# A change to a kernel

A Trainium2 kernel in raw Bass. Each change is traced through the code before it is run; then its result is given, and at the end why.

## The inputs

From the reference program:

~~~python
D_MODEL = 1024
BATCH = 1
SEQ = 1024
DEPTH = 1
GRID_W = 64
CTX_LEN = 256
A_HEAD_DIM = 64
A_HEADS = D_MODEL // A_HEAD_DIM
A_WIDTH = A_HEADS * A_HEAD_DIM
A_DECAY_LORA = 64
A_ICLR_LORA = 64
A_CONV = 3
R_QK_DIM = 256
R_HEADS = D_MODEL // R_QK_DIM
R_V_DIM = 2 * R_QK_DIM
R_QK_WIDTH = R_HEADS * R_QK_DIM
R_V_WIDTH = R_HEADS * R_V_DIM
R_CHUNK = 128
ROPE_BASE = 10000.0
NORM_EPS = 1e-6
A_GN_EPS = 64e-5
R_GN_EPS = 1e-5
L2_EPS = 1e-12
IN_SIZES = (3 * A_WIDTH, A_WIDTH, 2 * A_DECAY_LORA, 2 * A_ICLR_LORA,
            R_QK_WIDTH, R_QK_WIDTH, R_V_WIDTH, R_V_WIDTH, D_MODEL, D_MODEL)
N_IN = sum(IN_SIZES)
_first_inputs = first_inputs
_narrow_inputs = first_inputs
MIX_WIDTH = D_MODEL
ATTN_HEADS = 4
QK_HEAD_DIM = 64
V_HEAD_DIM = 2 * QK_HEAD_DIM
ATTN_WIDTH = ATTN_HEADS * V_HEAD_DIM
QK_WIDTH = ATTN_HEADS * 2 * QK_HEAD_DIM
ROT_DIM = QK_HEAD_DIM // 4
ROPE_THETA = 500000.0
QBLOCK = 128
RNN_WIDTH = MIX_WIDTH - ATTN_WIDTH
RNN_HEADS = 8
RNN_CONV_WIDTH = 4
def setup_inputs(seed=0):
    out = dict(first_inputs(seed))
    for name, value in second_inputs(seed + 1).items():
        if name != "x":
            out[name + "_2"] = value
    return out
def setup_inputs(seed=0):
    import zlib
    import numpy as np
    out = dict(_drawn_inputs(seed))
    spreads = {}
    factors = {}
    for name, (base, spread) in spreads.items():
        noise = np.random.default_rng([zlib.crc32(name.encode()), seed]).standard_normal(out[name].shape)
        drawn = base * np.exp(spread * noise) if base else spread * noise
        out[name] = jnp.asarray(drawn.astype(out[name].dtype))
    for name, factor in factors.items():
        out[name] = (out[name] * factor).astype(out[name].dtype)
    return out
~~~

## The kernel

This version passes the check below. Parts that the changes do not touch are left out, as marked.

~~~python
from contextlib import ExitStack
import numpy as np
import concourse.bass as bass
from concourse import mybir
F32 = mybir.dt.float32
F32R = mybir.dt.float32r
I32 = mybir.dt.int32
ALU = mybir.AluOpType
ACT = mybir.ActivationFunctionType
AX = mybir.AxisListType
P = 128
D = 1024
T = 1024
TC = 256
TA = T + TC
# ... lines 16 to 37 left out
    def done(self, ins):
        self.n += 1
        ins.then_inc(self.sem, 1)
        return ins
    def wait(self, back=0):
        self.eng.wait_ge(self.sem, self.it * self.per + (self.base + self.n - back))
def rep(ap, n):
    return ap.unsqueeze(1).to_broadcast([ap.shape[0], n, ap.shape[1]])
# ... lines 46 to 51 left out
class Ring:
    def __init__(self, nc, ctx):
        self.nc, self.uses = nc, 0
        sem = lambda n: ctx.enter_context(nc.semaphore(n))
# ... lines 56 to 68 left out
    def load(self, eng, src, i, per, l, split=False):
# ... lines 70 to 74 left out
        eng.dma_start(self.buf[:, b], src).then_inc(self.full[b], 16)
# ... lines 76 to 79 left out
    def split_hi(self, act, l):
# ... lines 81 to 83 left out
        self.nc.scalar.activation(self.hl[:, n % NBUF, 0], raw, ACT.Copy).then_inc(self.hi_done, 1)
# ... lines 85 to 89 left out
    def split_first(self, eng, scalar):
# ... lines 91 to 93 left out
        if scalar:
            self.landed(eng, 0, 0, 0)
            self.nc.scalar.activation(hi, raw, ACT.Copy).then_inc(self.hi_done, 1)
# ... lines 97 to 106 left out
def product3(nc, dst, a, b, start, stop, first=None):
    mm = nc.tensor.matmul(dst, a[0], b[0], start=start, stop=False)
    if first is not None:
        mm.then_inc(first, 1)
    nc.tensor.matmul(dst, a[0], b[1], start=False, stop=False)
    return nc.tensor.matmul(dst, a[1], b[0], start=False, stop=stop)
# ... lines 113 to 129 left out
def norm_inputs(nc, G, ring, xT, ada_w, w_first, u, uhl):
    MS, MT, CA, SP, SQ = 16, 24, 2 * HALF, TA // 2, TA // 4
    with ExitStack() as ctx:
        sb = lambda n, s: ctx.enter_context(nc.sbuf_tensor(n, s, F32))
        sem = lambda n: ctx.enter_context(nc.semaphore(n))
        par, ones, mod, eps, cst = G["par"], G["ones"], G["mod"], G["eps"], G["cst"]
        ident = cst[:, CST["ident"] * P:(CST["ident"] + 1) * P]
# ... lines 137 to 142 left out
        ps = ctx.enter_context(nc.psum_tensor("ps_norm", [P, 8, HALF], F32))
# ... lines 144 to 151 left out
        with nc.Block() as block:
            @block.sync
            def _(sp):
# ... lines 155 to 161 left out
                sp.dma_start(ident, G["cst_dram"][:, CST["ident"] * P:(CST["ident"] + 1) * P]).then_inc(ident_in, 16)
# ... lines 163 to 173 left out
            def _(act):
# ... lines 175 to 189 left out
                nc.scalar.activation(lines[0], ps[:, 4], ACT.Copy).then_inc(line_out, 1)
# ... lines 191 to 194 left out
                nc.scalar.activation(lines[1], ps[:, 5, 0:CH], ACT.Copy).then_inc(line_out, 1)
# ... lines 196 to 225 left out
            def _(dve):
# ... lines 227 to 239 left out
                def row(m0, tiles, bank, n):
# ... lines 241 to 261 left out
UNITS = [(i, part) for i in range(KT) for part in range(3)]
# ... lines 263 to 271 left out
def load_pair0(nc, sp, G, X):
    t, into = pair0(G), G["pre"]["b_in"]
    for x in range(2):
        sp.dma_start(t["K"][x], X["K"][0, x]).then_inc(into, 16)
        sp.dma_start(t["AC"][x], X["AR"][0, x, :, 8:10, 0]).then_inc(into, 16)
        sp.dma_start(t["B"][x], X["B"][0, x]).then_inc(into, 16)
    sp.dma_start(t["V"], X["V"][0]).then_inc(into, 16)
def project(nc, G, ring, u, uhl, w_in, w_rv, w_lora, proj, v_tok, X):
    COLS = [(0, HALF), (HALF, HALF), (2 * HALF, TC)]
    NB, NS = 6, 4
# ... lines 282 to 315 left out
    with ExitStack() as ctx:
        sb = lambda n, s: ctx.enter_context(nc.sbuf_tensor("pr_" + n, s, F32))
        sem = lambda n: ctx.enter_context(nc.semaphore("pr_" + n))
        par, epsv, cst = G["par"], G["eps"], G["cst"]
        K = lambda n: cst[:, CST[n] * P:(CST[n] + 1) * P]
        PC = lambda n, i: par[:, COL[n] + i:COL[n] + i + 1]
        ps = ctx.enter_context(nc.psum_tensor("pr_ps", [P, 8, HALF], F32))
# ... lines 323 to 326 left out
        AR = [area((5 + 2 * x) * HALF, 4, 2, P) for x in range(2)]
# ... lines 328 to 351 left out
        was = lambda e, eng, n, q: M[e].wait(eng, 0, f"{n}.{q}")
        did = lambda e, ins, n, q: M[e].done(ins, f"{n}.{q}")
        last = lambda n: "bonv" if UNITS[n][1] < 2 else "B1"
        x_units = lambda n: sum(UNITS[a][1] < 2 for a in range(n))
        with nc.Block() as block:
            @block.sync
            def _(sp):
# ... lines 359 to 368 left out
                def load_raw(n):
# ... lines 370 to 379 left out
                    src, dst, w = {0: (0, 1, w + 1), 1: (t0 - 1, 0, w + 1), 2: (t0, 1, w)}[part]
                    for q, e in enumerate("kvr" if part < 2 else "kv"):
                        sp.dma_start(raw[part][:, q, dst:dst + w], proj[tiles_of(i)[e], :, src:src + w]).then_inc(raw_in[part], 16)
# ... lines 383 to 386 left out
                def store_v(n):
# ... lines 388 to 390 left out
                    sp.dma_start(X["V"][i, :, t0:t0 + w], v_[:, 0:w]).then_inc(out_v, 16)
                def store_x(n, x):
# ... lines 393 to 395 left out
                    if part < 2:
                        sp.dma_start(X["AR"][i, x, :, t0 // P:(t0 + w) // P], AR[x][:]).then_inc(out_x[x], 16)
                    else:
                        sp.dma_start(X["AR"][i, x, :, t0 // P:(t0 + w) // P, 0], AR[x][:, 0:2, 0]).then_inc(out_x[x], 16)
                    sp.dma_start(X["B"][i, x, :, t0:t0 + w], cB[x][:, 0:w]).then_inc(out_x[x], 16)
                    sp.dma_start(X["K"][i, x, :, t0:t0 + w], mK[x][:, 0:w]).then_inc(out_x[x], 16)
                def store_bon(n):
# ... lines 403 to 405 left out
                    sp.dma_start(X["bonv"][i, :, t0:t0 + w], bon[:]).then_inc(out_bon, 16)
# ... lines 407 to 441 left out
            def _(pe):
                mmul = nc.tensor.matmul
                def dense(j):
# ... lines 445 to 447 left out
                    rows = slice(m * P, (m + 1) * P)
# ... lines 449 to 455 left out
                def opening():
                    for k in range(KT):
                        mdl.cut.wait(pe, k + 1 - KT)
                        for j in range(NB):
                            l, m, c, w = jobs[j]
                            rows = slice(m * P, (m + 1) * P)
# ... lines 462 to 472 left out
                def heads(bank, src, w):
                    return mmul(ps[:, bank, 0:w], K("heads64"), src[:, 0:w], start=True, stop=True)
# ... lines 475 to 509 left out
            def _(act):
                A = nc.scalar.activation
                def take(j):
# ... lines 513 to 516 left out
                    src = ps[:, j % NB, 0:w]
                    if kinds[j] == "lora":
                        A(lo[:, 0, c:c + w], src, ACT.Tanh).then_inc(taken[0], 1)
# ... lines 520 to 523 left out
                    if kinds[j] == "copy":
                        A(dst, src, ACT.Copy).then_inc(taken[0], 1)
                    else:
                        A(dst, src, ACT.Tanh, scale=0.5).then_inc(tanh, 1)
# ... lines 528 to 598 left out
            def _(dve):
                V = nc.vector
                def take(j):
# ... lines 602 to 605 left out
                    src = ps[:, j % NB, 0:w]
                    if kinds[j] == "lora":
                        V.tensor_copy(lo[:, 1, c:c + w], src).then_inc(taken[1], 1)
                        return
                    dst = stage[:, j % NS, 0:w]
                    if kinds[j] == "copy":
                        if j >= NS:
                            dve.wait_ge(stored[j % NS], stores(j % NS, j - NS))
                        V.tensor_copy(dst, src).then_inc(taken[1], 1)
                    else:
                        dve.wait_ge(tanh, gates[j])
                        if kinds[j] == "silu":
                            V.scalar_tensor_tensor(dst, dst, 1.0, src, ALU.add, ALU.mult).then_inc(taken[1], 1)
# ... lines 619 to 710 left out
                V.tensor_copy(by(chunk[:]), rep(K("chunk"), 4)).then_inc(der_ready, 1)
# ... lines 712 to 724 left out
class Marks:
    def __init__(self, nc, ctx, name, names):
        self.sem = ctx.enter_context(nc.semaphore(name)) if ctx is not None else nc.alloc_semaphore(name)
# ... lines 728 to 735 left out
    def done(self, ins, name):
        assert self.names[self.n % len(self.names)] == name, (self.names[self.n % len(self.names)], name)
        self.n += 1
        ins.then_inc(self.sem, 1)
    def wait(self, eng, i, name):
# ... lines 741 to 747 stand in the diff
         "after": f > p, "from": f >= p, "before": f < p, "upto": f <= p,
         "chunk": (f > 0) & (p >= 0),
# ... lines 750 to 756 stand in the diff
NT = TA // P
HP = D // P
PAIRS = [[8, 0, 2, 4, 6], [8, 6, 4, 2, 0]]
TILES = [[8, 9, 0, 1, 2, 3, 4, 5, 6, 7], [9, 8, 7, 6, 5, 4, 3, 2, 1, 0]]
LEVELS = 7
def rwkv(nc, G, proj, Xd, oa, v_tok, rope):
    with nc.cleanup_on_exit(), ExitStack() as ctx:
        sb = lambda n, s, d=F32: ctx.enter_context(nc.sbuf_tensor("b_" + n, s, d))
        sem = lambda n: nc.alloc_semaphore("b_" + n)
        cst, par = G["cst"], G["par"]
        K = lambda n: cst[:, CST[n] * P:(CST[n] + 1) * P]
        PC = lambda n, i: par[:, COL[n] + i:COL[n] + i + 1]
        AR = [[sb(f"AR{x}{b}", [P, 8, 2, P]) for x in range(2)] for b in range(2)]
        even = pair0(G)
        AC = [even["AC"], [sb(f"AC{x}", [P, 2, P])[:] for x in range(2)]]
        Bt = [even["B"], [sb(f"Bt{x}", [P, TA])[:] for x in range(2)]]
        Kt = [even["K"], [sb(f"Kt{x}", [P, TA])[:] for x in range(2)]]
        Vv = [even["V"], sb("V", [P, TA])[:]]
        o = [sb(f"o{b}", [P, T]) for b in range(2)]
        ga, bonv, osq = G["area"](7 * T, T), sb("bonv", [P, T]), sb("osq", [P, T])
        dmp = sb("dmp", [P, HP, 2, NT])
        two_sets = lambda n, shape: [[sb(f"{n}{x}{e}", shape) for e in range(2)] for x in range(2)]
        tri = two_sets("tri", [P, 4, P])
        MB = two_sets("MB", [P, 4, P + 64])
        MrkT = two_sets("MrkT", [P, 4, P])
# ... lines 782 to 790 stand in the diff
        MakT = [sb(f"MakT{x}", [P, 4, P]) for x in range(2)]
        C0 = [sb(f"C0{x}", [P, 4, P]) for x in range(2)]
        WN = [sb(f"WN{x}", [P, 4, 2, 64]) for x in range(2)]
        Wt, nY = [t[:, :, 0] for t in WN], [t[:, :, 1] for t in WN]
        GT = [sb(f"GT{x}", [P, 2, P]) for x in range(2)]
        QT = [sb(f"QT{x}", [P, 2, 64]) for x in range(2)]
        S = [sb(f"S{x}", [P, 2, 64]) for x in range(2)]
        ps = ctx.enter_context(nc.psum_tensor("b_ps", [P, 8, HALF], F32))
        bank = lambda x, b: ps[:, 4 * x + b]
# ... lines 800 to 815 stand in the diff
                    "act": ["C0"] + (["O"] if n in (1, 2) else []),
                    "dve": ["R", "W", "nY"] + (["GT"] if xs else []) + ["QT", "S0"] + (["S1"] if n < 4 else []) + (["O"] if n > 2 else [])}
        def marks(kind, names):
            return [{e: Marks(nc, None, f"b_{e}_{kind}{x}", sum(([f"{n}.{q}" for q in names(n)[e]] for n in range(5)), []))
                     for e in names(0)} for x in range(2)]
        F, L, B = marks("front", front_names), marks("level", level_names), marks("back", back_names)
# ... lines 822 to 827 left out
        set_up, s_zero = sem("set_up"), [sem("s_zero_fwd"), sem("s_zero_bwd")]
        UNITS_B = [(i, n) for i in range(HP) for n in range(5)]
        before = lambda i, n: (i, n - 1) if n else (i - 1, 4)
        after = lambda i, n: ((i, n + 1) if n < 4 else (i + 1, 0)) if (i, n) != UNITS_B[-1] else None
# ... lines 832 to 834 left out
        with nc.Block() as block:
            @block.sync
            def _(sp):
                def load(i):
# ... lines 839 to 842 left out
                    if i:
                        for x in range(2):
                            sp.dma_start(AC[b][x], Xd["AR"][i, x, :, 8:10, 0]).then_inc(data_in[b], 16)
                            sp.dma_start(Bt[b][x], Xd["B"][i, x]).then_inc(data_in[b], 16)
                            sp.dma_start(Kt[b][x], Xd["K"][i, x]).then_inc(data_in[b], 16)
# ... lines 848 to 876 left out
            @block.gpsimd
            def _(pool):
                tt, ts = nc.gpsimd.tensor_tensor, nc.gpsimd.tensor_scalar
                def front(i, n):
# ... lines 881 to 887 stand in the diff
                        F[x]["pool"].done(ts(Rr[x][:], AM[x][e][:].rearrange("p q a c -> p q (a c)"), 1.0, None, ALU.mult), f"{n}.AMr")
                def square(i):
                    t = o[i % 2]
                    dve_t.wait(pool, i, "omu")
                    pool_t.done(tt(osq[:], t[:], t[:], ALU.mult), "osq")
                def finish(i):
                    t = o[i % 2]
                    dve_t.wait(pool, i, "oaff")
                    pool.wait_ge(fin_in, 32 * i + 32)
# ... lines 897 to 903 stand in the diff
                        square(i - 1)
                    if n == 2 and i:
                        finish(i - 1)
                    if after(i, n):
                        front(*after(i, n))
            @block.scalar
            def _(act):
# ... lines 911 to 916 left out
                def keys_out(i, n, x):
                    e = par_of(i, n)
                    F[x]["pe"].wait(act, i, f"{n}.T1")
                    for c in range(2):
                        F[x]["act"].done(A(KV[x][e][:, c].rearrange("p (h t) c -> p h t c", h=2), by_head(bank(x, 1)[:, 256 * c:256 * c + 256]), ACT.Copy), f"{n}.{'KV'[c]}tok")
                def pairs_out(i, n, x):
                    e = par_of(i, n)
                    F[x]["pe"].wait(act, i, f"{n}.T0")
                    F[x]["act"].done(A(AM[x][e][:, :, 0].rearrange("p (h t) c -> p h t c", h=2), by_head(bank(x, 0)[:, 0:256]), ACT.Copy), f"{n}.Atok")
                    F[x]["act"].done(A(MB[x][e][:, :, P:P + 64].rearrange("p (h t) c -> p h t c", h=2), by_head(bank(x, 0)[:, 256:512]), ACT.Copy), f"{n}.Btok")
# ... lines 927 to 941 stand in the diff
                def out(i, n, x):
                    B[x]["pe"].wait(act, i, f"{n}.O1")
                    if i >= 2:
                        act.wait_ge(stored, 16 * (i - 1))
                    B[x]["act"].done(A(o[i % 2][:, at(x, n) * P:(at(x, n) + 2) * P], bank(x, 3)[:, 0:256], ACT.Copy), f"{n}.O")
# ... lines 947 to 977 left out
            def _(pe):
                mmul = nc.tensor.matmul
# ... lines 980 to 991 left out
                def turn_kv(i, n, x):
                    cols = lambda t: slice((at(x, n) + t) * P, (at(x, n) + t + 1) * P)
                    i_, n_ = before(i, n)
# ... lines 995 to 998 left out
                    if i_ >= 0:
                        L[x]["act"].wait(pe, i_, f"{n_}.X{last - 1}")
# ... lines 1001 to 1005 left out
                def turn_ab(i, n, x):
                    cols = lambda t: slice((at(x, n) + t) * P, (at(x, n) + t + 1) * P)
                    i_, n_ = before(i, n)
                    if i_ >= 0:
                        L[x]["dve"].wait(pe, i_, f"{n_}.G{last}")
# ... lines 1011 to 1024 left out
                def gram_b(i, n, x):
                    F[x]["act"].wait(pe, i, f"{n}.Btok")
                    F[x]["pe"].done(gram(i, n, x, Bt), f"{n}.gB")
                def gram_k(i, n, x):
                    F[x]["dve"].wait(pe, i, f"{n}.MrbT" if n else f"{n}.tri")
                    F[x]["pe"].done(gram(i, n, x, Kt), f"{n}.gK")
                def start(i, n, x):
                    e = par_of(i, n)
# ... lines 1033 to 1046 stand in the diff
                        F[x]["act"].wait(pe, i, f"{n}.AMv")
# ... lines 1048 to 1067 stand in the diff
                        if m > 1:
                            y_next(i, n, 1, m - 1)
                        g(i, n, 1, m)
                        if m < last:
# ... lines 1072 to 1080 left out
                def solve(i, n, x):
                    i_, n_ = before(i, n)
                    L[x]["act"].wait(pe, i, f"{n}.Y{last}")
                    F[x]["pool"].wait(pe, i, f"{n}.AMr")
                    if i_ >= 0:
                        if n_ == 0:
                            B[x]["dve"].wait(pe, i_, "0.QT")
                        else:
                            B[x]["act" if n_ <= 2 else "dve"].wait(pe, i_, f"{n_}.O")
# ... lines 1090 to 1098 left out
                def passing(i, n, x):
# ... lines 1100 to 1102 left out
                    for t in range(2):
                        for h in range(2):
                            q = 2 * h + t
                            mm = mmul(bank(x, 3)[64 * h:64 * h + 64, t * 192 + f0:(t + 1) * 192], Wt[x][:, q], MB[x][e][:, q, f0:192], start=True, stop=True)
                    B[x]["pe"].done(mm, f"{n}.GQ")
                half = lambda h: slice(64 * h, 64 * h + 64)
                tile = lambda n, x, k: TILES[x][2 * n + k] - at(x, n)
                passes = lambda n, k: not (n == 4 and k == 1)
                z_of = lambda n, x, k, h: bank(x, 2)[half(h), tile(n, x, k) * 64:tile(n, x, k) * 64 + 64]
                o_of = lambda n, x, k, h: bank(x, 3)[half(h), tile(n, x, k) * P:(tile(n, x, k) + 1) * P]
                def state_local(i, n, x, k):
                    e, t = par_of(i, n), tile(n, x, k)
# ... lines 1115 to 1120 stand in the diff
                        mmul(z_of(n, x, k, h), KV[x][e][:, 0, 2 * h + t], KV[x][e][:, 1, 2 * h + t], start=True, stop=False)
                    for h in range(2):
                        mmul(z_of(n, x, k, h), MB[x][e][:, 2 * h + t, P:P + 64], nY[x][:, 2 * h + t], start=False, stop=False)
                def out_local(i, n, x, k):
                    e, t = par_of(i, n), tile(n, x, k)
                    B[x]["dve"].wait(pe, i, f"{n}.QT")
                    for h in range(2):
                        mmul(o_of(n, x, k, h), KV[x][e][:, 1, 2 * h + t], MrkT[x][e][:, 2 * h + t], start=True, stop=False)
# ... lines 1129 to 1138 left out
                def out_carried(i, n, x, k):
                    s = (2 * n + k) % 2
                    if not passes(n, k):
                        B[x]["dve"].wait(pe, i, f"{n}.S0")
                    for h in range(2):
                        mm = mmul(o_of(n, x, k, h), S[x][half(h), s], GT[x][half(h), tile(n, x, k)], start=False, stop=True)
                    B[x]["pe"].done(mm, f"{n}.O{k}")
                def states(i, n, k):
                    for step, needed in ((state_local, passes(n, k)), (out_local, n), (state_carried, passes(n, k)), (out_carried, n)):
# ... lines 1148 to 1154 stand in the diff
                for i, n in UNITS_B:
                    nxt = after(i, n)
                    levels(i, n)
                    if nxt:
                        turn_kv(*nxt, 0)
                        turn_kv(*nxt, 1)
                    for x in range(2):
                        y_next(i, n, x, last)
# ... lines 1163 to 1184 left out
                variance(HP - 1)
            @block.vector
            def _(dve):
                V = nc.vector
# ... lines 1189 to 1200 stand in the diff
                        t = o[i % 2][:, h * HALF:(h + 1) * HALF]
                        dve_t.done(V.scalar_tensor_tensor(t, spare(h), -1.0 / 64, t, ALU.mult, ALU.add), name)
                def spread(i):
                    pe_t.wait(dve, i, "var")
                    for h, name in enumerate(("ovar0", "ovar")):
# ... lines 1206 to 1219 left out
                def masks_b(i, n, x):
                    e = par_of(i, n)
                    F[x]["pe"].wait(dve, i, f"{n}.gB")
                    F[x]["dve"].done(V.copy_predicated(tri[x][e][:], rep(strict[x].bitcast(I32), 4), two(x, 0)), f"{n}.tri")
                    if n:
                        F[x]["dve"].done(V.tensor_tensor(MB[x][e][:, :, 0:P], two(x, 1), rep(incl[x], 4), ALU.mult), f"{n}.MrbT")
                def masks_k(i, n, x):
                    e = par_of(i, n)
                    F[x]["pe"].wait(dve, i, f"{n}.gK")
                    F[x]["dve"].done(V.tensor_tensor(MakT[x][:], two(x, 0), rep(strict[x], 4), ALU.mult), f"{n}.MakT")
                    if n:
# ... lines 1231 to 1237 stand in the diff
                def refined(i, n, x):
                    B[x]["pe"].wait(dve, i, f"{n}.XR")
                    B[x]["dve"].done(V.tensor_tensor(Wt[x], C0[x][:, :, 0:64], heads(x, 3)[:, :, 0:64], ALU.add), f"{n}.W")
                    B[x]["dve"].done(V.scalar_tensor_tensor(nY[x], heads(x, 3)[:, :, 64:P], -1.0, C0[x][:, :, 64:P], ALU.mult, ALU.subtract), f"{n}.nY")
                def passed(i, n, x):
                    B[x]["pe"].wait(dve, i, f"{n}.GQ")
                    two_ = bank(x, 3)[:, 0:384].rearrange("p (t f) -> p t f", t=2)
# ... lines 1245 to 1313 left out
def rope_2d():
# ... lines 1315 to 1317 left out
    for a, pos in enumerate((np.repeat(np.arange(T // 64), 64), np.tile(np.arange(64), T // 64))):
# ... lines 1319 to 1322 left out
def retention(nc, G, ring, proj, v_tok, rope, oa, orr, w_next):
    NH = R_HEADS
    BWD = [9, 8, 7, 6, 5, 4, 3, 2, 1]
    with nc.cleanup_on_exit(), ExitStack() as ctx:
        sb = lambda n, s: ctx.enter_context(nc.sbuf_tensor("c_" + n, s, F32))
        sem = lambda n: nc.alloc_semaphore("c_" + n)
        cst, par, epsv = G["cst"], G["par"], G["eps"]
        K = lambda n: cst[:, CST[n] * P:(CST[n] + 1) * P]
# ... lines 1331 to 1347 left out
        ps = ctx.enter_context(nc.psum_tensor("c_ps", [P, 8, HALF], F32))
# ... lines 1349 to 1366 left out
        with nc.Block() as block:
            @block.sync
            def _(sp):
                def load(dst, src, into):
                    sp.dma_start(dst, src.rearrange("a p t -> p a t")).then_inc(into, 16)
# ... lines 1372 to 1428 left out
            def _(act):
# ... lines 1430 to 1432 left out
                for x, n in enumerate(("rest", "row")):
                    A(kd[:, x], lg[:, x], ACT.Exp, scale=K(n)[:, 0:1]).then_inc(col_ready, 1)
                    A(cd[:, x], lg[:, x], ACT.Exp, scale=float(P)).then_inc(col_ready, 1)
                for x, n in enumerate(("up", "down")):
                    for i in range(NH):
                        A(qd[:, x, i], K(n), ACT.Exp, scale=lg[:, x, i:i + 1]).then_inc(qd_ready, 1)
                for x, n in enumerate(("ahead", "behind")):
                    for i in range(NH):
                        A(decay[:, 4 * x + i], K(n), ACT.Exp, scale=lg[:, x, i:i + 1]).then_inc(ex_ready, 1)
                act.wait_ge(kd_ready, 1)
                act.wait_ge(eps_set, 1)
                def keys(i, g):
# ... lines 1445 to 1450 left out
                    A(two(KF), ps[:, 7], ACT.Copy, scale=kd[:, 0, i:i + 1]).then_inc(kd_done, 1)
                def late(i, t):
                    act.wait_ge(ob_done, ob_at(i, t))
                    A(ob[:, t], ps[:, 4 + t % 2], ACT.Copy).then_inc(ob_out, 1)
# ... lines 1455 to 1492 left out
            def _(pe):
                mmul = nc.tensor.matmul
# ... lines 1495 to 1503 left out
                            mm = nc.tensor.transpose(ps[:, 7, t * 256 + a * P:t * 256 + (a + 1) * P], k[i % 2][:, a, cols(2 * g + t)], K("ident"))
# ... lines 1505 to 1569 left out
                        mm = nc.tensor.transpose(ps[:, 6, f * P:(f + 1) * P], on[:, t % 2, f * P:(f + 1) * P], K("ident"))
# ... lines 1571 to 1598 left out
            def _(dve):
# ... lines 1600 to 1606 left out
                for x, n in enumerate(("from", "upto")):
                    part = decay[:, 4 * x:4 * x + 4]
                    V.scalar_tensor_tensor(part, part, 1.0 / 16, rep(K(n), NH), ALU.mult, ALU.mult).then_inc(dt_step, 1)
# ... lines 1610 to 1628 left out
                def weigh(Q, x, done, i, free):
# ... lines 1630 to 1633 left out
                    V.tensor_tensor(tiles(Q[:]), tiles(q[i % 2][:]), rep(qd[:, x, i], 16), ALU.mult).then_inc(done, 1)
# ... lines 1635 to 1719 left out
class Cut:
# ... lines 1721 to 1723 left out
    def hi(self, hl, k, src):
        self.nc.scalar.activation(hl[0][:, k], src, ACT.Copy).then_inc(self.hi_ready, 1)
    def lo(self, dve, hl, k, src, n=None):
        dve.wait_ge(self.hi_ready, self.base + (k if n is None else n) + 1)
        self.nc.vector.tensor_tensor(hl[1][:, k], src, hl[0][:, k].bitcast(F32), ALU.subtract).then_inc(self.lo_ready, 1)
    def wait(self, eng, tiles):
        eng.wait_ge(self.lo_ready, self.base + tiles)
HK = 4
# ... lines 1732 to 1748 left out
def mix(nc, G, ring, oa, orr, w_a, w_r, w_o, gates, xT, w2, w_v2, a1, qk, v, xg, x2, rope, table, mask, mask_dram):
    NB = 6
    MP, RP = 6, 8
    LAST = RP - 1
    with ExitStack() as ctx:
        sem = lambda n: ctx.enter_context(nc.semaphore(f"mx_{n}"))
        sb = lambda n, s, d=F32: ctx.enter_context(nc.sbuf_tensor(f"mx_{n}", s, d))
        par, mod, ones, epsv = G["par"], G["mod"], G["ones"], G["eps"]
        ident = G["cst"][:, CST["ident"] * P:(CST["ident"] + 1) * P]
# ... lines 1758 to 1781 left out
        ps = ctx.enter_context(nc.psum_tensor("mx_ps", [P, 8, HALF], F32))
# ... lines 1783 to 1789 left out
        with nc.Block() as block:
            @block.sync
            def _(sp):
                for p in range(RP):
                    if p < MP:
                        for k in range(HK):
# ... lines 1796 to 1798 left out
                            src = oa[n] if p < 2 else orr[n - 2 * HK]
                            if n >= 2:
                                sp.dma_start(raw[:, n % 2], src).then_inc(raw_in[n % 2], 16)
# ... lines 1802 to 1807 left out
            def _(pool):
# ... lines 1809 to 1817 left out
                for k in range(KT):
# ... lines 1819 to 1821 left out
                    for at in (0, 64):
                        for to in (0, 8):
                            pool.dma_start(swap[at + to:at + to + 8], qk[at + 8 - to:at + 16 - to, k]).then_inc(swapped, 16)
# ... lines 1825 to 1839 left out
            def _(act):
# ... lines 1841 to 1865 left out
                for m in range(KT):
# ... lines 1867 to 1869 left out
                    A(hp(0, m), other[:, m], ACT.Copy, scale=fw[:, m:m + 1]).then_inc(cut.hi_ready, 1)
# ... lines 1871 to 1876 left out
                A(sums, ps[:, 7], ACT.Copy).then_inc(root, 1)
# ... lines 1878 to 1917 left out
            def _(pe):
# ... lines 1919 to 1932 left out
                for p in range(RP):
                    hl = a[p % 2]
                    for g in range(2):
# ... lines 1936 to 1938 left out
                        if g == 0 and p == 0:
                            for k in range(HK):
                                cut.wait(pe, k + 1)
                                for j in range(NB):
                                    m, cols = j // 2, slice(j % 2 * HALF, (j % 2 + 1) * HALF)
                                    rows = slice(k * HALF + m * P, k * HALF + (m + 1) * P)
# ... lines 1945 to 1948 left out
                        for jj in range(NB if g == 0 and p == 0 else 0, 8):
# ... lines 1950 to 1952 left out
                            for k in range(HK):
                                rows = slice(k * HALF + m * P, k * HALF + (m + 1) * P)
# ... lines 1955 to 1959 left out
                for j in range(32):
                    if j % 4 == 0:
                        hi, lo = ring.split_ready(pe, 0, 0, 2 * RP + j // 4)
                    rows, cols = slice(j % 4 // 2 * P, j % 4 // 2 * P + P), slice(j % 2 * HALF, (j % 2 + 1) * HALF)
# ... lines 1964 to 1973 left out
                    if j in (1, 2):
                        pe.wait_ge(root, j)
                        for h in range(2):
                            rows = slice(64 * h, 64 * h + 64)
# ... lines 1978 to 1995 left out
                for c in range(2):
                    hi, lo = ring.split_ready(pe, 0, 0, 2 * RP + 8 + c)
                    for t in range(T // P):
                        j = 32 + 8 * c + t
                        bank_free(N1 + j)
                        rows = slice(t * P, (t + 1) * P)
# ... lines 2002 to 2114 left out
def attend(nc, G, ring, qk, v, mask, w_a, w_x, xr, gr, cat, w_next):
    LAM0 = 0.8 - 0.6
    with nc.cleanup_on_exit(), ExitStack() as ctx:
        sem = lambda m: nc.alloc_semaphore(f"at_{m}")
        sb = lambda n, s, d=F32: ctx.enter_context(nc.sbuf_tensor("at_" + n, s, d))
# ... lines 2120 to 2130 left out
        ra, ix, aa, a2, tt = (sb(n, [P, T]) for n in ("ra", "ix", "aa", "a2", "tt"))
        y = sb("y", [P, 2, T])
        hb, l0, l1 = sb("hb", [P, 4, RT]), sb("l0", [P, 2, RT]), sb("l1", [P, RT])
        ps = ctx.enter_context(nc.psum_tensor("at_ps", [P, 8, HALF], F32))
        par = G["par"]
        K = lambda n: G["cst"][:, CST[n] * P:(CST[n] + 1) * P]
# ... lines 2137 to 2146 left out
        S = ps[:, 0:4].rearrange("p (c b) f -> p c (b f)", c=2)
        TR = ps[:, 4:6].rearrange("p a f -> p (a f)")
        flat_at = lambda h, x: ps[:, 4 + x] if h + 1 == A_HEADS else ps[:, 1 + 2 * x]
        with nc.Block() as block:
# ... lines 2151 to 2168 left out
            def _(pe):
                pe.wait_ge(lstep, 1)
                nc.tensor.matmul(ps[:, 7, 0:2], K("heads64"), lp[:], start=True, stop=True).then_inc(lam_s, 1)
# ... lines 2172 to 2191 left out
                        mm = nc.tensor.transpose(TR[:, b * P:(b + 1) * P], p[:, n % 2, 0, b * P:(b + 1) * P], K("ident"))
# ... lines 2193 to 2220 left out
                        mm = nc.tensor.transpose(flat_at(h, t // 4)[:, t % 4 * P:(t % 4 + 1) * P], raw[:, h % 2, t], K("ident"))
# ... lines 2222 to 2352 left out
                V.tensor_copy(id_r[:], K("ident")).then_inc(rounded, 1)
# ... lines 2354 to 2469 left out
def out_up(nc, G, ring, cat, w_o, x2, w_up, w_down, xb, ff, out):
    NB, RP, DP = 6, 2, FT // HK
# ... lines 2472 to 2474 left out
    with ExitStack() as ctx:
        sem = lambda n: ctx.enter_context(nc.semaphore(f"ou_{n}"))
        sb = lambda n, s, d=F32: ctx.enter_context(nc.sbuf_tensor(f"ou_{n}", s, d))
        par, epsv = G["par"], G["eps"]
        ident = G["cst"][:, CST["ident"] * P:(CST["ident"] + 1) * P]
# ... lines 2480 to 2488 left out
        up_made, up_taken, padded, step, convolved, gelu, done = (
            sem(m) for m in ("up_made", "up_taken", "padded", "step", "convolved", "gelu", "done"))
        stored = [sem("stored0"), sem("stored1")]
        d_in, d_made, d_taken, d_stored = [sem("d_in0"), sem("d_in1")], sem("d_made"), sem("d_taken"), sem("d_stored")
        ps = ctx.enter_context(nc.psum_tensor("ou_ps", [P, 8, HALF], F32))
# ... lines 2494 to 2502 left out
        with nc.Block() as block:
# ... lines 2504 to 2550 left out
            def _(act):
# ... lines 2552 to 2556 left out
                for m in range(KT):
                    if m % 4 == 0:
                        ring.split_hi(act, m // 4 + 1)
                    if m % 2 == 0:
                        k = m // 2
                        src = source(act, HK + k)
# ... lines 2563 to 2612 left out
            def _(pe):
# ... lines 2614 to 2629 left out
                for p in range(RP):
                    for g in range(2):
# ... lines 2632 to 2634 left out
                        if g == 0 and p == 0:
                            for n, k in enumerate(ORDER):
                                cut.wait(pe, n + 1)
                                for j in range(NB):
                                    m, cols = j // 2, slice(j % 2 * HALF, (j % 2 + 1) * HALF)
                                    rows = slice(k * HALF + m * P, k * HALF + (m + 1) * P)
# ... lines 2641 to 2644 left out
                        for jj in range(8):
# ... lines 2646 to 2655 left out
                            for k in range(HK):
                                rows = slice(k * HALF + m * P, k * HALF + (m + 1) * P)
# ... lines 2658 to 2669 left out
                for l in range(FT):
                    hi, lo = ring.split_ready(pe, 0, 0, 2 * RP + l)
                    for m in range(2):
                        n = 2 * l + m
                        rows = slice(m * P, (m + 1) * P)
# ... lines 2675 to 2692 left out
                for p in range(DP):
                    hl = b[p % 2]
                    for g in range(2):
# ... lines 2696 to 2698 left out
                        if g == 0 and p == 0:
                            for k in range(HK):
                                cut.wait(pe, NS + k + 1)
                                for j in range(8):
# ... lines 2703 to 2705 left out
                                    rows = slice(k * HALF + m * P, k * HALF + (m + 1) * P)
# ... lines 2707 to 2711 left out
                        for jj in range(8):
# ... lines 2713 to 2715 left out
                            for k in range(HK):
                                rows = slice(k * HALF + m * P, k * HALF + (m + 1) * P)
# ... lines 2718 to 2721 left out
            def _(dve):
# ... lines 2723 to 2734 left out
                for p in range(RP):
                    for m in range(KT):
                        for h in range(2):
# ... lines 2738 to 2742 left out
                            src = ps[:, j % NB]
                            if p:
                                if m == 0 and h == 0:
                                    dve.wait_ge(r_ready, 1)
                                src = part
# ... lines 2748 to 2815 left out
def build(nc, din, out):
    with ExitStack() as ctx:
        sb = lambda n, s: ctx.enter_context(nc.sbuf_tensor(n, s, F32))
        G = {"par": sb("par", [P, N_PAR]), "ones": sb("ones", [P, P]), "mod": sb("mod", [P, 24, 2]),
             "eps": sb("eps", [P, 8]), "cst": sb("cst", [P, len(CST) * P]), "par_dram": din["par"], "cst_dram": din["cst"]}
        dram = lambda n, s: nc.dram_tensor(n, s, F32, kind=SCRATCH).ap()
# ... lines 2822 to 2825 left out
        X = {"AR": dram("ar", [KT, 2, P, TA // P, 2, P]), "B": dram("bt", [KT, 2, P, TA]), "K": dram("kt", [KT, 2, P, TA]),
# ... lines 2827 to 2865 left out
def layouts(z):
    def rows(a):
        a = np.asarray(a)
        return a.reshape(-1, P).T
# ... lines 2870 to 2927 left out
~~~

## The check

Each version is built for the chip and then run in the instruction-level simulator with its race detector on. The run must end, and the outputs must be finite and agree with the reference within bounds. A version can fail by a data race, a semaphore race, a deadlock, NaN or inf, wrong values, a read of memory that it has not written, or a refusal by the build. The simulator fills memory that was never written with NaN and refuses most reads of bytes that still belong to an earlier tile.

## Change 1, to the kernel above

~~~diff
--- before.py
+++ after.py
@@ -741,7 +741,7 @@
         eng.wait_ge(self.sem, i * len(self.names) + self.at[name])
 CST = {n: k for k, n in enumerate(
     ["ident", "ident64", "heads64", "after", "from", "before", "upto", "chunk", "rot", "ahead", "behind", "up", "down",
-     "row", "rest"] + [f"lev{m}" for m in range(7)])}
+     "row", "rest"] + [f"lev{m}" for m in range(6)])}
 def constants():
     p, f = np.arange(P)[:, None], np.arange(P)[None, :]
     t = {"ident": p == f, "ident64": p % 64 == f % 64, "heads64": p // 64 == f // 64,
@@ -750,7 +750,8 @@
          "rot": (p == f + 64) * -1.0 + (f == p + 64) * 1.0,
          "ahead": np.maximum(f - p, 0), "behind": np.maximum(p - f, 0),
          "up": f + 1 + 0 * p, "down": P - f + 0 * p, "row": p + 0 * f, "rest": P - 1 - p + 0 * f}
-    for m in range(7):
+    p, f = p % 64, f % 64
+    for m in range(6):
         t[f"lev{m}"] = 1.0 * (p == f) - 1.0 * ((p >> (m + 1) == f >> (m + 1)) & (p >> m != f >> m))
     return np.concatenate([t[n] for n in CST], axis=1).astype(np.float32)
 W_DECAY = float(np.exp(-0.5))
@@ -782,9 +783,11 @@
         AM = two_sets("AM", [P, 4, 2, 64])
         KV = two_sets("KV", [P, 2, 4, 64])
         Mr = [sb(f"Mr{x}", [P, 4, P], F32R) for x in range(2)]
-        X = [sb(f"X{x}", [P, 4, P], F32R) for x in range(2)]
-        Y0 = [sb(f"Y0{x}", [P, 4, P], F32R) for x in range(2)]
+        X = [sb(f"X{x}", [P, 4, 64], F32R) for x in range(2)]
+        Y0 = [sb(f"Y0{x}", [P, 4, 64], F32R) for x in range(2)]
+        Yb = [sb(f"Yb{x}", [P, 4, 64], F32R) for x in range(2)]
         Y = [sb(f"Y{x}", [P, 4, P], F32R) for x in range(2)]
+        Gb = [sb(f"Gb{x}", [P, 4, 64], F32R) for x in range(2)]
         Gs = [sb(f"G{x}", [P, 4, P], F32R) for x in range(2)]
         Rr = [sb(f"Rr{x}", [P, 4, P], F32R) for x in range(2)]
         ident_r = sb("ident_r", [P, P], F32R)
@@ -800,16 +803,22 @@
         heads = lambda x, b: ps[:, 4 * x + b].rearrange("p (q f) -> p q f", q=4)
         by_head = lambda t: t.rearrange("p (t h c) -> p h t c", t=2, h=2)
         spare = lambda h: bank(h, 3)
+        rows = lambda b: slice(64 * b, 64 * b + 64)
+        low = lambda x, b, f: ps[0:64, 4 * x + b, f:f + 256].rearrange("p (q f) -> p q f", q=4)
+        g_at = lambda x, b: low(x, b, 0)
+        x_at = lambda x, b: low(x, b, 256)
+        y_at = lambda x, b: low((x + b) % 2, 2, 256 * b)
+        src, dst = [0, 1], [1, 0]
         lev = range(1, LEVELS)
         last = LEVELS - 1
         def front_names(n):
             xs = n > 0
-            return {"pe": ["T1", "T0", "gB", "gK", "XT", "MakV"], "act": ["Ktok", "Vtok", "Atok", "Btok", "X0", "AMv"],
-                    "dve": ["tri", "MrbT", "MakT", "MrkT"] if xs else ["tri", "MakT"], "pool": ["Y0", "Mr", "AMr"]}
+            return {"pe": ["T1", "T0", "gB", "gK", "XT", "MakV"], "act": ["Ktok", "Vtok", "Atok", "Btok", "X0a", "X0", "AMv"],
+                    "dve": ["tri", "MrbT", "MakT", "MrkT"] if xs else ["tri", "MakT"], "pool": ["Y0a", "Y0", "Mr", "AMr"]}
         def level_names(n):
-            xy = sum(([f"X{m}", f"Y{m}"] if m < last else [f"Y{m}"] for m in lev), [])
+            xy = sum(([f"X{m}a", f"X{m}", f"Y{m}a", f"Y{m}"] if m < last else [f"Y{m}"] for m in lev), [])
             return {"pe": sum(([f"G{m}", f"X{m}", f"Y{m}"] if m < last else [f"G{m}", f"Y{m}"] for m in lev), []),
-                    "act": xy, "dve": [f"G{m}" for m in lev]}
+                    "act": xy, "dve": sum(([f"G{m}a", f"G{m}"] if m < last else [f"G{m}"] for m in lev), [])}
         def back_names(n):
             xs = n > 0
             return {"pe": ["C0", "MC", "XR", "GQ", "Z0"] + (["O0"] if xs else []) + (["Z1"] if n < 4 else []) + (["O1"] if xs else []),
@@ -881,7 +890,9 @@
                     e = par_of(i, n)
                     for x in range(2):
                         F[x]["dve"].wait(pool, i, f"{n}.tri")
-                        F[x]["pool"].done(tt(Y0[x][:], tri[x][e][:], rep(K("lev0"), 4), ALU.mult), f"{n}.Y0")
+                        for b, name in enumerate(("Y0a", "Y0")):
+                            F[x]["pool"].done(tt(Y0[x][rows(b)], tri[x][e][rows(b), :, rows(b)], rep(K("lev0")[rows(b), 0:64], 4), ALU.mult), f"{n}.{name}")
+                            F[x]["pool"].wait(pool, i, f"{n}.{name}")
                         F[x]["pool"].done(ts(Mr[x][:], tri[x][e][:], 1.0, None, ALU.mult), f"{n}.Mr")
                     for x in range(2):
                         F[x]["act"].wait(pool, i, f"{n}.AMv")
@@ -897,7 +908,7 @@
                     pool_t.done(tt(t[:], t[:], bonv[:], ALU.add), "o3")
                     pool_t.wait(pool, i, "o3")
                     pool_t.done(tt(t[:], t[:], ga[:], ALU.mult), "o4")
-                pool.wait_ge(set_up, 8)
+                pool.wait_ge(set_up, 10)
                 front(0, 0)
                 for i, n in UNITS_B:
                     if n == 0 and i:
@@ -927,15 +938,22 @@
                 def start_out(i, n, x):
                     e = par_of(i, n)
                     F[x]["pe"].wait(act, i, f"{n}.XT")
-                    F[x]["act"].done(A(X[x][:], heads(x, 1), ACT.Copy), f"{n}.X0")
+                    for b, name in enumerate(("X0a", "X0")):
+                        F[x]["act"].done(A(X[x][rows(b)], x_at(x, b), ACT.Copy), f"{n}.{name}")
                     F[x]["pe"].wait(act, i, f"{n}.MakV")
-                    F[x]["act"].done(A(AM[x][e][:, :, 1], bank(x, 0)[:, 0:256].rearrange("p (q c) -> p q c", q=4), ACT.Copy), f"{n}.AMv")
+                    F[x]["act"].done(A(AM[x][e][:, :, 1], bank(x, 2)[:, 0:256].rearrange("p (q c) -> p q c", q=4), ACT.Copy), f"{n}.AMv")
                 def x_out(i, n, x, m):
                     L[x]["pe"].wait(act, i, f"{n}.X{m}")
-                    L[x]["act"].done(A(X[x][:], heads(x, 1), ACT.Copy), f"{n}.X{m}")
+                    for b, name in enumerate((f"X{m}a", f"X{m}")):
+                        L[x]["act"].done(A(X[x][rows(b)], x_at(x, b), ACT.Copy), f"{n}.{name}")
                 def y_out(i, n, x, m):
                     L[x]["pe"].wait(act, i, f"{n}.Y{m}")
-                    L[x]["act"].done(A(Y[x][:], heads(x, 2), ACT.Copy), f"{n}.Y{m}")
+                    if m == last:
+                        L[x]["act"].done(A(Y[x][rows(src[x]), :, rows(dst[x])], y_at(x, 0), ACT.Copy), f"{n}.Y{m}")
+                    else:
+                        for b, name in enumerate((f"Y{m}a", f"Y{m}")):
+                            to = Yb[x][rows(b)] if m < last - 1 else Y[x][rows(b), :, rows(b)]
+                            L[x]["act"].done(A(to, y_at(x, b), ACT.Copy), f"{n}.{name}")
                 def solved(i, n, x):
                     B[x]["pe"].wait(act, i, f"{n}.C0")
                     B[x]["act"].done(A(C0[x][:], heads(x, 3), ACT.Copy), f"{n}.C0")
@@ -1033,14 +1051,24 @@
                     F[x]["dve"].wait(pe, i, f"{n}.MrkT" if n else f"{n}.MakT")
                     F[x]["pool"].wait(pe, i, f"{n}.Y0")
                     for q in range(4):
-                        mm = mmul(bank(x, 1)[:, q * P:(q + 1) * P], Y0[x][:, q], ident_r[:], start=True, stop=True)
+                        for b in range(2):
+                            mm = mmul(x_at(x, b)[:, q], Y0[x][rows(b), q], ident_r[rows(b), rows(b)], start=True, stop=True)
                     F[x]["pe"].done(mm, f"{n}.XT")
                     for q in range(4):
-                        mm = mmul(bank(x, 0)[:, q * 64:(q + 1) * 64], MakT[x][:, q], KV[x][e][:, 1, q], start=True, stop=True)
+                        mm = mmul(bank(x, 2)[:, q * 64:(q + 1) * 64], MakT[x][:, q], KV[x][e][:, 1, q], start=True, stop=True)
                     F[x]["pe"].done(mm, f"{n}.MakV")
                 def quad(bk, lhsT, rhs):
                     for q in range(4):
                         mm = mmul(bk[:, q * P:(q + 1) * P], lhsT[:, q], rhs[:, q], start=True, stop=True)
+                    return mm
+                def blocks(at_, lhsT, rhs):
+                    for q in range(4):
+                        for b in range(2):
+                            mm = mmul(at_(b)[:, q], lhsT(b)[:, q], rhs(b)[:, q], start=True, stop=True)
+                    return mm
+                def corner(out_, lhsT, rhs):
+                    for q in range(4):
+                        mm = mmul(out_[:, q], lhsT[:, q], rhs[:, q], start=True, stop=True)
                     return mm
                 def g(i, n, x, m):
                     if m == 1:
@@ -1048,20 +1076,35 @@
                         F[x]["pool"].wait(pe, i, f"{n}.Mr")
                     else:
                         L[x]["act"].wait(pe, i, f"{n}.X{m - 1}")
-                    L[x]["pe"].done(quad(bank(x, 0), Mr[x], X[x]), f"{n}.G{m}")
+                    if m < last:
+                        mm = blocks(lambda b: g_at(x, b), lambda b: Mr[x][rows(b), :, rows(b)], lambda b: X[x][rows(b)])
+                    else:
+                        mm = corner(g_at(x, 0), Mr[x][rows(src[x]), :, rows(dst[x])], X[x][rows(src[x])])
+                    L[x]["pe"].done(mm, f"{n}.G{m}")
                 def x_next(i, n, x, m):
                     L[x]["dve"].wait(pe, i, f"{n}.G{m}")
                     if m > 1:
                         L[x]["act"].wait(pe, i, f"{n}.Y{m - 1}")
-                    L[x]["pe"].done(quad(bank(x, 1), Y0[x] if m == 1 else Y[x], Gs[x]), f"{n}.X{m}")
+                    was = Y0[x] if m == 1 else Yb[x]
+                    L[x]["pe"].done(blocks(lambda b: x_at(x, b), lambda b: was[rows(b)], lambda b: Gb[x][rows(b)]), f"{n}.X{m}")
                 def y_next(i, n, x, m):
                     i_, n_ = before(i, n)
                     if m == 1 and i_ >= 0:
-                        B[x]["dve"].wait(pe, i_, f"{n_}.S1" if n_ < 4 else f"{n_}.S0")
+                        for z in range(2):
+                            B[z]["dve"].wait(pe, i_, f"{n_}.S1" if n_ < 4 else f"{n_}.S0")
                     if m == last:
                         L[x]["dve"].wait(pe, i, f"{n}.G{m}")
                         L[x]["act"].wait(pe, i, f"{n}.Y{m - 1}")
-                    L[x]["pe"].done(quad(bank(x, 2), Gs[x], Y0[x] if m == 1 else Y[x]), f"{n}.Y{m}")
+                    if x == 1 and m < last:
+                        L[0]["act"].wait(pe, i, f"{n}.Y{m}")
+                    if x == 0 and m > 1:
+                        L[1]["act"].wait(pe, i, f"{n}.Y{m - 1}")
+                    if m < last:
+                        was = Y0[x] if m == 1 else Yb[x]
+                        mm = blocks(lambda b: y_at(x, b), lambda b: Gb[x][rows(b)], lambda b: was[rows(b)])
+                    else:
+                        mm = corner(y_at(x, 0), Gb[x][rows(dst[x])], Y[x][rows(dst[x]), :, rows(dst[x])])
+                    L[x]["pe"].done(mm, f"{n}.Y{m}")
                 def levels(i, n):
                     for m in lev:
                         g(i, n, 0, m)
@@ -1115,6 +1158,9 @@
                     if k == 0:
                         if n:
                             B[x]["dve"].wait(pe, i, f"{n - 1}.S1")
+                        if after(i, n):
+                            i_, n_ = after(i, n)
+                            F[x]["act"].wait(pe, i_, f"{n_}.AMv")
                     else:
                         B[x]["dve"].wait(pe, i, f"{n}.S0")
                     for h in range(2):
@@ -1148,7 +1194,7 @@
                         if needed:
                             for x in range(2):
                                 step(i, n, x, k)
-                pe.wait_ge(set_up, 8)
+                pe.wait_ge(set_up, 10)
                 for step in (turn_kv, turn_ab, gram_b, gram_k, start):
                     for x in range(2):
                         step(0, 0, x)
@@ -1189,12 +1235,14 @@
                 dm = G["dm"]
                 V.tensor_copy(ident_r[:], K("ident")).then_inc(set_up, 1)
                 for x in range(2):
+                    V.tensor_scalar(Y[x][:], rep(K("ident"), 4), 0.0, None, ALU.mult).then_inc(set_up, 1)
+                for x in range(2):
                     V.tensor_copy(tri[x][0][:], rep(K("ident"), 4)).then_inc(set_up, 1)
                     V.tensor_copy(tri[x][1][:], rep(K("ident"), 4)).then_inc(set_up, 1)
                 V.tensor_tensor(dmp[:, :, 0, NT - 1:NT], dm[:, :, 0, NT - 1:NT], dm[:, :, 0, 0:1], ALU.mult).then_inc(set_up, 1)
                 V.tensor_tensor(dmp[:, :, 0, 0:NT - 1], dm[:, :, 0, 0:NT - 1], dm[:, :, 0, 1:NT], ALU.mult).then_inc(set_up, 1)
                 V.tensor_tensor(dmp[:, :, 1, 1:NT], dm[:, :, 1, 1:NT], dm[:, :, 1, 0:NT - 1], ALU.mult).then_inc(set_up, 1)
-                dve.wait_ge(set_up, 8)
+                dve.wait_ge(set_up, 10)
                 def center(i):
                     pe_t.wait(dve, i, "mu")
                     for h, name in enumerate(("omu0", "omu")):
@@ -1231,7 +1279,11 @@
                         F[x]["dve"].done(V.tensor_tensor(MrkT[x][e][:], two(x, 1), rep(incl[x], 4), ALU.mult), f"{n}.MrkT")
                 def join(i, n, x, m):
                     L[x]["pe"].wait(dve, i, f"{n}.G{m}")
-                    L[x]["dve"].done(V.tensor_tensor(Gs[x][:], heads(x, 0), rep(K(f"lev{m}"), 4), ALU.mult), f"{n}.G{m}")
+                    if m == last:
+                        L[x]["dve"].done(V.tensor_scalar(Gb[x][rows(dst[x])], g_at(x, 0), -1.0, None, ALU.mult), f"{n}.G{m}")
+                    else:
+                        for b, name in enumerate((f"G{m}a", f"G{m}")):
+                            L[x]["dve"].done(V.tensor_tensor(Gb[x][rows(b)], g_at(x, b), rep(K(f"lev{m}")[0:64, 0:64], 4), ALU.mult), f"{n}.{name}")
                 def residual(i, n, x):
                     B[x]["pe"].wait(dve, i, f"{n}.MC")
                     B[x]["dve"].done(V.tensor_tensor(Gs[x][:], AM[x][par_of(i, n)][:].rearrange("p q a c -> p q (a c)"), heads(x, 3), ALU.subtract), f"{n}.R")
~~~

### Trace

1. Hunks in diff order.
 - `CST`: drops `lev6`; level masks now use p%64, f%64.
 - Buffers: `X`, `Y0` become [P,4,64]; `Yb`, `Gb` [P,4,64] F32R are added.
 - Views: `g_at`, `x_at`, `y_at` on partitions 0:64; `src`, `dst`; marks gain the `...a` names.
 - Pool: `Y0` in two halves; `set_up` 8 to 10 on pool, PE and DVE.
 - ACT: `X0`, `X{m}`, `Y{m}` in halves; `AMv` reads bank 2 instead of bank 0.
 - PE: `XT`, `G`, `X`, `Y` in 64-blocks, the last level as one corner; `MakV` goes to bank 2; new cross-direction waits and an `AMv` wait in `state_local`.
 - DVE: two zero fills of `Y`; `join` writes `Gb`.

2. Constants. `K("lev0")[rows(b), 0:64]` at b=1 has p%64 = 0..63 and f = 0..63, the same mask as b=0. `join` uses `K(f"lev{m}")[0:64, 0:64]` for m=1..5 only, and the m=6 branch needs no mask. `lev6` was last in the list, so no other offset moves.

3. Space. Per x, `X` and `Y0` each lose 4·64·4 = 1024 bytes per partition; `Yb` and `Gb` each add 1024. The net is zero, and `cst` shrinks by 512 bytes.

4. `set_up` count: ident_r 1, `Y` 2, `tri` 4, `dmp` 3, total 10. All are DVE increments, and the three printed waits read 10.

5. Mark order. Pool: Y0a, Y0, Mr per x, then AMr; names match. ACT `X0a`, `X0`, `AMv` match. Level ACT: m=1..5 gives X{m}a, X{m}, Y{m}a, Y{m}; m=6 only Y6. DVE: G{m}a, G{m} to 5, then G6. Counts agree with the loops.

6. Algebra. With M = `Mr` and Y = X^T, the passing form is G = M^T X, Gs = G·lev, X' = Y^T Gs, Y' = Gs^T Y. Blocks of 64 are independent for m=1..5. At m=6 the block G[dst,src] is M[src,dst]^T X[src,src]. The code has `Mr[x][rows(src[x]), :, rows(dst[x])], X[x][rows(src[x])]`. It is stored negated in `Gb[rows(dst)]`, then Y'[src,dst] = Gb^T Y[dst,dst]. The code has exactly that, and ACT writes `Y[x][rows(src[x]), :, rows(dst[x])]`. For x=0 this needs M nonzero in the upper corner (rows 0:64, columns 64:128), for x=1 in the lower. The definition of `strict` is left out; opposite masks for the two directions fit the swapped `src`, `dst`.

7. Who fills `Y`? `to = Yb[...] if m < last - 1 else Y[...]`: m=1..4 fill `Yb`, m=5 fills both diagonal blocks of `Y`, m=6 the corner. The [dst,src] corner stays at the setup zero, because nothing writes it again. `x_next(5)` and `y_next(5)` read Y4 from `Yb`; `y_next(6)` reads Y5 from `Y`. No NaN-filled byte is reached.

8. Operands. Each matmul pair shares start partition 64b with K=64, and output starts at partition 0 with 64 columns: tile position (64b, 0). `ident_r[rows(b), rows(b)]` agrees. Pool's two inputs and output all start at 64b. DVE `join` reads PSUM partition 0 and SBUF partition 0 and writes 64b, so two SBUF inputs in different quadrants do not arise. Every fp32r operand is written into an F32R tile. ACT output moving from partitions 0:64 to 64:128 starts on a quadrant boundary; the Trainium skill gives no prohibition, so this is left as a small build risk.

9. Do row tiles share a bank? The Trainium skill's PSUM page says that different row tiles may not write one bank together. `g_at` and `x_at` put b=0 in bank 4x and b=1 in 4x+1. `y_at`: x=0 uses bank 2 (b=0) and bank 6 (b=1); x=1 uses bank 6 (b=0) and bank 2 (b=1). Inside one call the banks differ. Across calls, `y_next(1,m)` waits `L[0]["act"] ... Y{m}`, and `y_next(0,m)` waits `L[1]["act"] ... Y{m-1}`, so the other row tile has landed and been read. At m=6, x=1 uses row tile 64 on bank 4; it first waits `X5` on ACT, which follows the earlier writes there. `y_next(0,6)` takes bank 2 after ACT Y5 of both directions, and `y_next(1,6)` bank 6 after its own Y5 and, through `y_next(1,5)`, direction 0's Y5.

10. Engine collisions on banks 0 and 1. `x_next(m)` waits DVE `G{m}`, the second half, so both reads are done. `g(m+1)` waits ACT `X{m}`, also the second half. `XT` waits `MrkT` or `MakT`, after the Gram reads. While ACT reads `X0` in banks 0 and 1, PE writes `MakV` in bank 2; this explains the move.

11. Reuse of SBUF. `Gb` for m+1 is written after PE `G{m+1}`, which the mark order puts after `Y{m}`. `X{m}` is overwritten after PE `X{m}`, past `G{m}`. `Yb` is overwritten after PE `Y{m}`, past `X{m}`. `Y` of the next unit is first overwritten after PE `Y5`, well past the solve. The skill's TensorE page states that matmuls complete in program order, so these hold.

12. Could the level waits cycle? Trip m=1: g(0), g(1), then X and Y work; at m=2 `y_next(1,1)` needs ACT Y1 of x=0, whose PE source was issued earlier. The middle trip m=3 repeats that with Y2. At m=6 `y_next(1,5)` precedes `g(1,6)`, and `y_next(0,6)` follows. ACT's order is left out; any order that, level by level, puts x=0's X and Y before x=1's closes it.

13. Bank 2 with `MakV`. In unit (0,0) `y_next(0,1)` writes bank 6, which x=1's `MakV` used; `g(1,1)` precedes it and waits for `AMv` of direction 1. In later units `y_next(…,1)` waits S of both directions, and each `state_local` at k=0 waited for `AMv` of its direction. The z groups start after that wait, so `MakV` cannot clear their bits.

14. Two order questions remain. Does `start(nxt)` come after ACT read `Y6`, and does `start_out(nxt)` on ACT come ahead of `out` of this unit? The PE lines 1163 to 1184 and ACT 947 to 977 are left out. For the first, `solve` waits `Y{last}`; for the second, the new `AMv` wait would hang if `start` followed `states`. The printed lines show neither a race nor a cycle.

15. Weighing. The riskiest new access is `MakV` in bank 2 between Y6 and z, closed towards z by `F[x]["act"].wait(pe, i_, f"{n_}.AMv")` and towards the next levels by the S waits of both directions. Algebra, counts, space and row-tile banks close. If it fails, the unseen order around bank 2 would most likely give a race or a hang. A pass is forecast.

Verdict before the run: it passes the check (chance of passing: 77 in 100).

### Result

The version passed the check. It also gave the right result on a Trainium2 chip.

## Why change 1 passed

A near version failed with a data race:

~~~text
PsumBankConflict: PSUM bank conflict (core 0): Activation READ(b_ps) and the earlier PE WRITE(b_ps) both use PSUM bank 0, partitions 0-31, and nothing orders them: the earlier instruction is PE instruction #6762 and engine Activation is only synchronized with PE instructions through #6758.
Prior Instruction I-16902 :  PE Matmult out=[dt.float32@b_ps_set+192:[[4096, 128], [1, 64]]] in=[dt.float32@b_KV00_set+448:[[512, 128], [1, 64]], dt.float32@b_MakT0_set+384:[[512, 128], [1, 128]]] start_tensor_calc=True stop_tensor_calc=True tile_size=(128, 128) tile_position=(0, 0)  update:S[b_pe_front0]++1
[cut]
~~~

From that version to this one:

~~~diff
--- before.py
+++ after.py
@@ -942,5 +942,5 @@
                         F[x]["act"].done(A(X[x][rows(b)], x_at(x, b), ACT.Copy), f"{n}.{name}")
                     F[x]["pe"].wait(act, i, f"{n}.MakV")
-                    F[x]["act"].done(A(AM[x][e][:, :, 1], bank(x, 0)[:, 0:256].rearrange("p (q c) -> p q c", q=4), ACT.Copy), f"{n}.AMv")
+                    F[x]["act"].done(A(AM[x][e][:, :, 1], bank(x, 2)[:, 0:256].rearrange("p (q c) -> p q c", q=4), ACT.Copy), f"{n}.AMv")
                 def x_out(i, n, x, m):
                     L[x]["pe"].wait(act, i, f"{n}.X{m}")
@@ -1056,5 +1056,5 @@
                     F[x]["pe"].done(mm, f"{n}.XT")
                     for q in range(4):
-                        mm = mmul(bank(x, 0)[:, q * 64:(q + 1) * 64], MakT[x][:, q], KV[x][e][:, 1, q], start=True, stop=True)
+                        mm = mmul(bank(x, 2)[:, q * 64:(q + 1) * 64], MakT[x][:, q], KV[x][e][:, 1, q], start=True, stop=True)
                     F[x]["pe"].done(mm, f"{n}.MakV")
                 def quad(bk, lhsT, rhs):
@@ -1096,4 +1096,8 @@
                         L[x]["dve"].wait(pe, i, f"{n}.G{m}")
                         L[x]["act"].wait(pe, i, f"{n}.Y{m - 1}")
+                    if x == 1 and m < last:
+                        L[0]["act"].wait(pe, i, f"{n}.Y{m}")
+                    if x == 0 and m > 1:
+                        L[1]["act"].wait(pe, i, f"{n}.Y{m - 1}")
                     if m < last:
                         was = Y0[x] if m == 1 else Yb[x]
@@ -1155,4 +1159,7 @@
                         if n:
                             B[x]["dve"].wait(pe, i, f"{n - 1}.S1")
+                        if after(i, n):
+                            i_, n_ = after(i, n)
+                            F[x]["act"].wait(pe, i_, f"{n_}.AMv")
                     else:
                         B[x]["dve"].wait(pe, i, f"{n}.S0")
~~~

The near version broke at the `MakV` writes that follow `XT` on PE. X0 is now read from two banks: `x_at(x, 0)` is bank 4x, `x_at(x, 1)` bank 4x+1. ACT may start on X0a as soon as `F[x]["pe"].wait(act, i, f"{n}.XT")` passes, while PE goes straight on to the four `MakV` matmuls.

In the near version `MakV` went to `bank(x, 0)`, the bank X0a reads. Its message fits: the PE write at `b_ps_set+192` is q = 3 of `MakV` for x = 0 (in `b_MakT0`), PE #6762, and Activation is synchronized only through #6758, four matmuls earlier, which fits the end of `XT`. The reader's line is cut, but between ACT's waits on `XT` and `MakV` for x = 0 the printed code reads bank 0 only in X0a (X0 reads bank 1), so the reader is X0a. The columns differ (0 to 255 against 256 to 511), but the bank decides: the message reports the bank and partitions 0-31, and the Trainium skill's PSUM page says that any two of TensorE, ScalarE and VectorE in one bank and quadrant at the same time collide.

Here `MakV` goes to `bank(x, 2)` and AMv reads it there. That bank also holds the state products, so `state_local` at k = 0 gained `F[x]["act"].wait(pe, i_, f"{n_}.AMv")`, which puts AMv's read before PE's z writes. Dropping that wait alone was not run. The diff also adds two waits to `y_next`, which order the two directions' row tiles in banks 2 and 6 (step 9); the message does not concern them, and they were not run apart either. The older kernel read X0 from bank 1 with `MakV` in bank 0, so the two were apart.

The trace in hindsight. Step 10 decided it: "While ACT reads `X0` in banks 0 and 1, PE writes `MakV` in bank 2", stated for direction 0; for direction 1 the banks are 4, 5 and 6. Step 13 closed the bank-2 reuse with the AMv wait and the S waits. Recounted and right: `set_up` 1 + 2 + 4 + 3 = 10, 1024 bytes per buffer, `Yb` for m = 1 to 4.

Steps 12, 13 and 14 leaned on left-out lines: the ACT order, the place of `y_next` for direction 0 in the level loop, and where `start` of the next unit stands. Step 6 assumed the form of `strict`. The pass settles the hang of step 14 and the build doubt of step 8; the chip run gave the right result too.

To carry over. When a result is split over two PSUM banks, list for each bank which other engine's writes follow on the producer's queue before the producer's next wait that covers the reader's read; disjoint columns of one bank do not separate two engines. When an output moves to another bank, check the order against that bank's later writers as well.
